# A change to a kernel

A Trainium2 kernel in raw Bass. Each change is traced through the code before it is run; then its result is given, and at the end why.

## The inputs

From the reference program:

~~~python
D_MODEL = 1024
BATCH = 1
SEQ = 128
DEPTH = 2
DEC_BATCH = 1
DEC_SEQ = 512
PAST_LEN = 128
GRID_W = 64
HEAD_DIM = 64
NA_HEADS = 8
NA_WIDTH = NA_HEADS * HEAD_DIM
FNET_GROUPS = 4
FNET_GROUP_DIM = 128
FNET_WIDTH = FNET_GROUPS * FNET_GROUP_DIM
WIN_ROWS = 8
WIN_COLS = 16
D_FF = 2816
N_SUB = 3
N_MOD = 3 * N_SUB
IN_WIDTH = 3 * NA_WIDTH + FNET_WIDTH + 2 * D_MODEL
Q_BLOCK = 128
ATTN_SCALE = HEAD_DIM ** -0.5
ALPHA = (2 * DEPTH) ** 0.25
BETA = (8 * DEPTH) ** -0.25
LN_EPS = 1e-5
NEG_INF = -1e30
kernel_name = 'hybrid_fnet_natten_macaron_deepnorm_step'
_drawn_inputs = setup_inputs
def setup_inputs(seed: int = 0) -> dict:
    key = jax.random.key(seed)
    ks = jax.random.split(key, 20)
    nrm = lambda k_, shape, s: jax.random.normal(k_, shape, jnp.float32) * s
    return {
        'x_prompt': nrm(ks[0], (BATCH, SEQ, D_MODEL), 1.0),
        'x_sample': nrm(ks[1], (DEC_BATCH, DEC_SEQ, D_MODEL), 1.0),
        'cache_k': nrm(ks[2], (DEC_BATCH, DEPTH, NA_HEADS, PAST_LEN, HEAD_DIM), 1.0),
        'cache_v': nrm(ks[3], (DEC_BATCH, DEPTH, NA_HEADS, PAST_LEN, HEAD_DIM), 1.0),
        'c': nrm(ks[4], (DEC_BATCH, D_MODEL), 1.0),
        'c_ctx': nrm(ks[5], (D_MODEL,), 1.0),
        'w_ada': nrm(ks[6], (DEPTH, D_MODEL, N_MOD * D_MODEL), 0.5 * D_MODEL ** -0.5),
        'b_ada': nrm(ks[7], (DEPTH, N_MOD * D_MODEL), 0.01),
        'ln_g': 1.0 + nrm(ks[8], (DEPTH, N_SUB, D_MODEL), 0.01),
        'ln_b': nrm(ks[9], (DEPTH, N_SUB, D_MODEL), 0.01),
        'w_ff1_up': nrm(ks[10], (DEPTH, D_MODEL, 2 * D_FF), D_MODEL ** -0.5),
        'w_ff1_down': nrm(ks[11], (DEPTH, D_FF, D_MODEL), BETA * D_FF ** -0.5),
        'w_in': nrm(ks[12], (DEPTH, D_MODEL, IN_WIDTH), D_MODEL ** -0.5),
        'rpb': nrm(ks[13], (DEPTH, NA_HEADS, 2 * WIN_ROWS - 1, 2 * WIN_COLS - 1), 0.02),
        'w_fourier': nrm(ks[14], (DEPTH, FNET_WIDTH, D_MODEL), BETA * FNET_WIDTH ** -0.5),
        'w_na_out': nrm(ks[15], (DEPTH, NA_WIDTH, D_MODEL), BETA * NA_WIDTH ** -0.5),
        'w_out': nrm(ks[16], (DEPTH, D_MODEL, D_MODEL), BETA * D_MODEL ** -0.5),
        'w_ff2_up': nrm(ks[17], (DEPTH, D_MODEL, 2 * D_FF), D_MODEL ** -0.5),
        'w_ff2_down': nrm(ks[18], (DEPTH, D_FF, D_MODEL), BETA * D_FF ** -0.5),
    }
def setup_inputs(seed=0):
    import zlib
    import numpy as np
    out = dict(_drawn_inputs(seed))
    spreads = {}
    factors = {'cache_k': 8.0, 'cache_v': 8.0, 'b_ada': 4.264, 'rpb': 8.0, 'w_na_out': 3.68}
    for name, (base, spread) in spreads.items():
        noise = np.random.default_rng([zlib.crc32(name.encode()), seed]).standard_normal(out[name].shape)
        drawn = base * np.exp(spread * noise) if base else spread * noise
        out[name] = __import__('jax').numpy.asarray(drawn.astype(out[name].dtype))
    for name, factor in factors.items():
        out[name] = (out[name] * factor).astype(out[name].dtype)
    return out
~~~

## The kernel

This version passes the check below. Parts that the changes do not touch are left out, as marked.

~~~python
import numpy as np
from contextlib import ExitStack
import concourse.bass as bass
import concourse.mybir as mybir
F32 = mybir.dt.float32
F32R = mybir.dt.float32r
BF16 = mybir.dt.bfloat16
ALU = mybir.AluOpType
ACT = mybir.ActivationFunctionType
AX_X = mybir.AxisListType.X
P = 128
D = 1024
KD = D // P
DEPTH = 2
LAT, CTX = 512, 128
T = LAT + CTX
HT = T // 2
# ... lines 18 to 20 left out
GRID_W, ROWS = 64, LAT // 64
WIN = 16
# ... lines 23 to 28 left out
QTILE = 16
# ... lines 30 to 38 left out
ADA_SUB = 3 * KD
TILES = 94
# ... lines 41 to 43 left out
FIRST_ADA = 2 * KD
EARLY = 4
class Count:
    def __init__(self, sem, per_layer, first=0):
        self.sem, self.per_layer, self.first = sem, per_layer, first
        self.base, self.n = first, 0
    def at(self, back=0):
        return self.base + (self.n - back)
# ... lines 52 to 54 left out
def over(eng, trips, steps, body, met):
# ... lines 56 to 63 left out
    for (c, base, n), (_, s) in zip(kept, steps):
        c.base, c.n = base, n + trips * s
def check_counts(counts):
    for c in counts:
        assert c.at() == c.first + DEPTH * c.per_layer, (c.sem, c.at(), c.first, c.per_layer)
def build(nc, a):
    ctx = ExitStack()
    with ctx:
        def sb(name, shape, dt=F32):
            return ctx.enter_context(nc.sbuf_tensor(name, shape, dt))
        def sem(name):
            return ctx.enter_context(nc.semaphore(name))
        X = sb("X", [P, KD, T])
        Uh = sb("Uh", [P, KD, T], F32R)
        Ul = sb("Ul", [P, KD, T], F32R)
# ... lines 79 to 81 left out
        ada_w = sb("ada_w", [P, 2, D])
        junk = sb("junk", [P, D], BF16)
        csilu = sb("csilu", [P, 2, D])
# ... lines 85 to 92 left out
        bada = sb("bada", [P, (1 + DEPTH * 3) * ADA_SUB])
        mods = [sb(f"mods{s}", [P, 2, ADA_SUB]) for s in range(3)]
        acc4 = sb("acc4", [P, 2, 2])
        lnm = sb("lnm", [P, 2, 2, KD])
# ... lines 97 to 100 left out
        def at(name, off, shape, dt=F32):
            size = 4 * int(np.prod(shape[1:]))
            assert off + size <= zone_bytes, (name, off + size)
            return nc.alloc_sbuf_tensor_at(name, shape, dt, offset=z0 + off)
# ... lines 105 to 109 left out
        u32 = at("u32", 35840, [P, 4, HT])
        sq = at("sq", 40960, [P, 4, HT])
        total = at("total", 46080, [P, 2, HT])
        sqtotal = at("sqtotal", 48640, [P, 2, HT])
        def spare(name, hi, lo):
            return at(name + "_hi", hi, [P, 16, P], F32R), at(name + "_lo", lo, [P, 16, P], F32R)
        spare_f = spare("spare_f", 5120, 13312)
# ... lines 117 to 128 stand in the diff
        G = at("G", 19456, [P, 4, ROWS, TW])
        ckT = at("ckT", 25600, [P, 4, P])
        mask = at("mask", 27648, [P, 3, 256])
        stat = at("stat", 30720, [P, 8, 4])
        pr = at("pr", 33280, [P, 3, 384])
# ... lines 134 to 147 left out
        Yh = at("Yh", 20480, [P, 4, T], F32R)
        Yl = at("Yl", 30720, [P, 4, T], F32R)
        Mh = at("Mh", 51200, [P, KD, T], F32R)
        Ml = at("Ml", 71680, [P, KD, T], F32R)
        sig = at("sig", 40960, [P, 4, 2, HT])
# ... lines 153 to 162 stand in the diff
            return psum[:, 2 + i % 2, lo:hi]
        def head_out(i):
            return psum[:, 4 + i % 2, 0:HD]
        def piece_out(f, w):
            return psum[:, 6 + f % 2, 0:w]
# ... lines 168 to 172 left out
        s_cst = sem("const_loaded")
# ... lines 174 to 176 left out
        s_wsplit = sem("w_split")
        s_wstart = sem("w_tile_started")
        s_aload = [sem(f"ada_loaded{s}") for s in range(2)]
        s_adone = sem("ada_chunk_done")
        s_ada0 = [sem(f"first_ada_loaded{k}") for k in range(KD)]
# ... lines 182 to 187 stand in the diff
        s_init = sem("constants_ready")
        s_full = sem("psum_full")
        s_free = sem("psum_free")
        s_func = sem("function_done")
        s_h = sem("hidden_ready")
# ... lines 193 to 195 left out
        s_u = sem("u_ready")
# ... lines 197 to 228 left out
        def make(which, **other):
            per = dict(PER_LAYER)
            sems = dict(
                tile=s_wstart, use=s_free, full=s_full, func=s_func, h=s_h, mods=s_mods, u32=s_u32,
                sum=s_sum, added=s_added, sqsum=s_sqsum, var=s_var, std=s_std, u=s_u, mean=s_mean, xc=s_xc, sq=s_sq, xn=s_xn, y=s_y, att=s_att, max=s_max,
                sc=s_sc, exp=s_exp, of=s_of, fill=s_fill, fev=s_fev, pt=s_pt, ptc=s_ptc, o=s_o, mix=s_mix, mrg=s_mrg,
                kv=s_kv, ada=s_adone, dve=s_dve, wraw=s_wload[0], whi=s_whi)
            first = dict(use=4, tile=1, ada=1, u=2 * KD, u32=2 * KD, mrg=4) | other
            return {k: Count(sems[k], per[k], first.get(k, 0)) for k in which}
        @block.sync
# ... lines 239 to 255 stand in the diff
            sp.dma_start(cst[:, :, :], a["dft_small"]).then_inc(s_cst, 16)
            for t in range(2, 20):
                sp.wait_ge(s_wsplit, t - 1)
                sp.dma_start(w_raw[:, t % 2, :, :], a["wstream"][t]).then_inc(s_wload[t % 2], 16)
                if t >= 4:
                    c = t - 4
                    for r in range(ROWS):
                        src = a["rpb"][:, ROWS - 1 - r:2 * ROWS - 1 - r, QTILE - 1 - c:QTILE - 1 - c + TW]
                        sp.dma_start(a["gath"][:, c * ROWS + r, :, :], src).then_inc(s_gath, 16)
            with sp.Fori(10, DEPTH * TILES // 2) as j:
                for s in range(2):
                    sp.wait_ge(s_wsplit, j * 2 + (s - 1))
                    sp.dma_start(w_raw[:, s, :, :], a["wstream"][j * 2 + s]).then_inc(s_wload[s], 16)
            for h in range(2):
                for k in range(KD):
                    cols = slice(h * HT, (h + 1) * HT)
                    sp.wait_ge(s_y, DEPTH * PER_LAYER["y"] - 2 * KD + (h * KD + k + 1))
                    sp.dma_start(a["yT"][k][:, cols], X[:, k, cols]).then_inc(s_out, 16)
            sp.wait_ge(s_out, 16 * 2 * KD)
        @block.tensor
        def _(pe):
# ... lines 277 to 279 left out
            def products(out, left, right, first, last):
                (lh, ll), (rh, rl) = left, right
                pe.matmul(out, lh, rh, start=first, stop=False)
                pe.matmul(out, lh, rl, start=False, stop=False)
                return pe.matmul(out, ll, rh, start=False, stop=last)
            def take(spare=None):
                pe.wait_ge(s_wsplit, tile.at())
                tile.next()
                if spare is not None:
                    return spare
                slot[0] ^= 1
                return w_hi[:, slot[0] ^ 1, :, :], w_lo[:, slot[0] ^ 1, :, :]
            def started(mm, tiles=1):
                mm.then_inc(s_wstart, tiles)
            class Tiles:
                def __init__(self):
                    self.left = 0
                def block(self, n=1):
                    if self.left == 0:
                        self.now = take()
# ... lines 300 to 308 left out
            def next_use():
                pe.wait_ge(s_free, use.at(3))
                use.next()
                use_no[0] += 1
                return use_no[0] - 1
# ... lines 314 to 373 left out
            def down(nk, mh, ml, n0, n1, tiles, ready=None):
                for n in range(n0, n1):
                    u = next_use()
                    mm = stationary(tiles, [bank(u, h, 0, HT) for h in range(2)],
# ... lines 378 to 385 left out
            def u_ready(h, k):
                pe.wait_ge(s_u, C["u"].at() + (h * KD + k + 1))
            def both(tiles, h, per_k):
                us = [next_use() for _ in tiles]
                for k in range(KD):
                    u_ready(h, k)
                    for u, t in zip(us, tiles):
                        for b in range(2):
                            wh, wl = [w[:, b * KD + k, :] for w in t]
                            rh, rl = half(Uh, Ul, h)(k)
# ... lines 396 to 404 left out
            def one(t, h, begun=0, between=None):
                u = next_use()
                for b in range(2):
                    for k in range(KD):
                        wh, wl = [w[:, b * KD + k, :] for w in t]
                        rh, rl = half(Uh, Ul, h)(k)
                        out = bank(u, b, 0, HT)
                        m1 = pe.matmul(out, wh, rh, start=(k == 0), stop=False)
                        if begun and (b, k) == (0, 0):
                            started(m1, begun)
                        pe.matmul(out, wh, rl, start=False, stop=False)
                        mm = pe.matmul(out, wl, rh, start=False, stop=(k == KD - 1))
                filled(mm)
            def first_up():
                tiles = [take(), take()]
                both(tiles, 0, started)
                un = next_use()
                mean_of(un)
                late = [take(spare_f)]
                one(late[0], 0)
                variance_of(un)
                late.append(take(spare_h))
                one(late[1], 0)
                both(tiles, 1, None)
                one(late[0], 1, 2)
# ... lines 430 to 435 stand in the diff
                        rh, rl = half(Uh, Ul, h)(k)
                        out = bank(u, b, 0, HT)
                        m1 = pe.matmul(out, wh, rh, start=(k == 0), stop=False)
                        if (t, h, b, k) == (tiles[0], 0, 0, 0):
                            started(m1)
                        pe.matmul(out, wh, rl, start=False, stop=False)
# ... lines 442 to 469 stand in the diff
                else:
                    opening()
                for group, size in enumerate(GROUPS):
                    def up(i):
                        tiles = Tiles()
                        for m in range(2):
                            pair = tiles.block(16)
                            for h in range(2):
                                u = next_use()
                                for b in range(2):
                                    for k in range(KD):
                                        wh, wl = [w[:, b * KD + k, :] for w in pair]
                                        rh, rl = half(Uh, Ul, h)(k)
                                        out = bank(u, b, 0, HT)
                                        m1 = pe.matmul(out, wh, rh, start=(k == 0), stop=False)
                                        tiles.started(m1)
# ... lines 486 to 495 left out
                down_halves(size, Hh, Hl, lambda h, k: hidden_ready(k), [spare_f])
            def attention(hh):
# ... lines 498 to 502 left out
                for i in range(N + 3):
                    if i < N:
# ... lines 505 to 513 left out
                        if j < QB:
# ... lines 515 to 517 left out
                            mm = pe.matmul(psum[:, i % 2, 256:384], q, ckT[po:po + HD, 2 * hh + hp, :],
# ... lines 519 to 576 left out
            def fourier_pieces():
                held = {}
                def token_piece(t):
# ... lines 580 to 583 left out
                    for k in range(KD):
                        uh, ul = Uh[:, k, t * P:(t + 1) * P], Ul[:, k, t * P:(t + 1) * P]
# ... lines 586 to 608 left out
                def context_channels(f):
                    ch, cl = [c[:, 2:4, :] for c in (cst_h, cst_l)]
                    for g in range(2):
                        fh, fl = [x[:, 4, g * P:(g + 1) * P] for x in (Fh, Fl)]
                        mm = products(psum[:, 6 + f % 2, 256 * g:256 * g + 256], (fh, fl), (ch, cl), True, True)
# ... lines 614 to 620 left out
                def piece(f, stored):
# ... lines 622 to 624 left out
                        return wave_piece(f, f - 5, stored)
                    if f in (7, 9):
                        return wave_piece(f, (f - 7) // 2, stored)
                    if f in (8, 10):
                        return channel_piece(f, (f - 8) // 2, stored)
                    if f == 11:
# ... lines 631 to 637 stand in the diff
                mean_of(un)
                v_tile = take(spare_v)
                for t in range(2):
                    token_use(t, v_tile)
                variance_of(un)
                both(tiles, 1, None)
# ... lines 644 to 647 left out
                tiles = Tiles()
                for m in range(4):
                    if m == 2:
                        attention_stored()
                    u = next_use()
                    filled(stationary(tiles, [bank(u, h, 0, HT) for h in range(2)],
                                      [half(Uh, Ul, h) for h in range(2)], KD))
                v_tile = take()
# ... lines 656 to 658 left out
                for c in range(4):
                    if c == 2:
                        attention_stored()
                    u = next_use()
# ... lines 663 to 667 left out
                def gates(i):
                    tiles = Tiles()
                    for pair in range(2):
                        for m in range(2):
                            blk = tiles.block(16)
                            for h in range(2):
                                u = next_use()
                                for b in range(2):
                                    for k in range(KD):
                                        wh, wl = [w[:, b * KD + k, :] for w in blk]
                                        rh, rl = half(Uh, Ul, h)(k)
                                        out = bank(u, b, 0, HT)
                                        m1 = pe.matmul(out, wh, rh, start=(k == 0), stop=False)
                                        tiles.started(m1)
# ... lines 682 to 684 left out
                        blk = tiles.block(16)
                        if pair == 0:
                            pe.wait_ge(s_mix, C["mix"].at())
                        for m in range(2):
                            for h in range(2):
                                u = next_use()
                                for b, src in enumerate(((Yh, Yl), (Oh, Ol))):
                                    for k in range(4):
# ... lines 693 to 696 left out
                                        tiles.started(m1)
# ... lines 698 to 701 left out
                merged = C["mrg"].at()
                C["mrg"].next(2 * KD)
                def merged_ready(h, k):
                    pe.wait_ge(s_mrg, merged + (2 * k + 1 if h == 0 else 2 * KD))
                down_halves(KD, Mh, Ml, merged_ready, spare_o)
# ... lines 707 to 713 stand in the diff
            variance_of(un)
            assert slot[0] == 0
            check_counts(C.values())
        @block.scalar
        def _(act):
            C = make("use full func mods u32 u xc sq added var std xn y att max exp pt ptc o mrg ada kv wraw whi".split())
            use = C["use"]
            w_slot, raw_slot = [0], [0]
            def round_tile(back=0, spare=None):
                r = raw_slot[0]
                raw_slot[0] ^= 1
                if r == 0:
                    C["wraw"].next(16)
                act.wait_ge(s_wload[r], C["wraw"].at())
                C["whi"].next()
                act.wait_ge(s_wstart, C["whi"].at(back))
                if spare is None:
                    hi = w_hi[:, w_slot[0], :, :]
                    w_slot[0] ^= 1
                else:
                    hi = spare[0][:, :, :]
                act.activation(hi, w_raw[:, r, :, :], ACT.Copy).then_inc(s_whi, 1)
            def down_tiles(with_ada):
                def trip(i):
                    round_tile()
                    if with_ada:
                        ada_pair()
                    round_tile()
                over(act, 2, [(C["wraw"], 16), (C["whi"], 2)] + [(C["ada"], 2)] * with_ada, trip, act_met)
            def load_ada(chunk, s):
                act.dma_start(ada_w[:, s, :], a["ada"][chunk]).then_inc(s_aload[s], 16)
            def ada_pair():
                for s in (1, 0):
                    c = C["ada"].at()
                    if not isinstance(c, int):
                        c = act.snap(c)
                    act.wait_ge(s_adone, c)
                    load_ada(c + FIRST_ADA, s)
                    C["ada"].next()
            def squares(h):
                for k in range(KD):
# ... lines 755 to 757 left out
                    act.activation(sq[:, k % 4, :], X[:, k, h * HT:(h + 1) * HT], ACT.Square).then_inc(s_sq, 1)
# ... lines 759 to 766 left out
            def finish(l, s, h, between=None):
                for k in range(KD):
                    act.wait_ge(s_xn, C["xn"].next())
                    C["u32"].next()
                    if (l, s) != (DEPTH - 1, 2):
                        act.wait_ge(s_u, C["u"].at() + (h * KD + k - 3))
# ... lines 773 to 776 left out
                        act.wait_ge(s_u32, C["u32"].at())
                    col = l * (3 * KD) + (s * KD + k)
                    act.activation(X[:, k, h * HT:(h + 1) * HT], X[:, k, h * HT:(h + 1) * HT], ACT.Identity,
# ... lines 780 to 785 left out
            def last_products(l, s, spares, more):
                round_tile()
                for i, spare in enumerate(spares):
                    round_tile(1 + i, spare)
                skip(KD // 2 + 1)
                squares(0)
                if more:
                    round_tile(len(spares))
                deviation(use_no[0], 0)
                if more:
                    round_tile(len(spares))
                act.wait_ge(s_mods, C["mods"].next())
# ... lines 798 to 804 left out
            def gate_half():
                u = use_no[0]
                act.wait_ge(s_full, C["full"].next())
                act.wait_ge(s_free, use.at(1))
                act.activation(sg[:, u % 2, :], bank(u, 1, 0, HT), ACT.Silu).then_inc(s_func, 1)
                C["func"].next()
                use.next()
                use_no[0] += 1
            def first_up(l, s):
                prev = (l, s - 1) if s else (l - 1, 2)
                round_tile(1, spare_f)
                squares(1)
                round_tile(2, spare_h)
                gate_half()
                gate_half()
                deviation(use_no[0], 1)
                finish(*prev, 1, {5: [gate_half]})
                for _ in range(3):
                    gate_half()
                round_tile(1)
                ada_pair()
                gate_half()
                gate_half()
# ... lines 828 to 884 stand in the diff
                    first_up(l, s)
                else:
                    opening()
                for group, size in enumerate(GROUPS):
                    def up(i):
                        for e in range(4):
                            if e % 2 == 0:
                                round_tile()
                            gate_half()
                            if e == 0:
                                ada_pair()
                    start = use_no[0]
                    n = size // 2 - (EARLY // 2 if group == 0 else 0)
                    over(act, n, [(use, 4), (C["full"], 4), (C["func"], 4), (C["ada"], 2), (C["wraw"], 16),
# ... lines 899 to 903 left out
                    if group == 1:
                        ada_pair()
                last_products(l, s, [spare_f], not (s and l == DEPTH - 1))
            def attention():
                for i in range(N + 2):
# ... lines 909 to 914 left out
                    if 2 <= i:
# ... lines 916 to 920 left out
                        act.activation(PT[:, b % 3, 0:w], turned(b, 0, w), ACT.Copy).then_inc(s_ptc, 1)
                        C["ptc"].next()
                    if i in (1, 8, 12):
                        round_tile()
                C["o"].next(3)
                use_no[0] += -use_no[0] % 4
            def value_copies(t):
                act.wait_ge(s_full, C["full"].next())
                if t < 3:
                    i = act.activation(V[0:64, 4 + t, :], bank(use_no[0], 0, 0, 256, 64, 128), ACT.Copy)
                if 0 < t < 4:
                    i = act.activation(V[64:128, 3 + t, :], bank(use_no[0], 0, 0, 256, 0, 64), ACT.Copy)
# ... lines 933 to 949 left out
            def mixing(l):
# ... lines 951 to 1010 left out
        def _(dve):
# ... lines 1012 to 1015 left out
            def low_tile(spare=None):
                r = raw_slot[0]
                raw_slot[0] ^= 1
                if spare is None:
                    hi, lo = w_hi[:, w_slot[0], :, :], w_lo[:, w_slot[0], :, :]
                    w_slot[0] ^= 1
                else:
                    hi, lo = [w[:, :, :] for w in spare]
                dve.wait_ge(s_whi, C["whi"].next())
                dve.tensor_tensor(lo, w_raw[:, r, :, :], hi.bitcast(F32), ALU.subtract).then_inc(s_wsplit, 1)
# ... lines 1026 to 1035 left out
            def ada_pair(target, where, loaded, at=None):
                for s in range(2):
                    dve.wait_ge(s_aload[s], loaded)
                    link(dve.tensor_tensor_reduce(junk[:, :], ada_w[:, s, :], csilu[:, 0, :], 1.0, 0.0, ALU.mult,
                                                  ALU.add, acc4[:, 0, s:s + 1]))
                    i = dve.tensor_tensor_reduce(junk[:, :], ada_w[:, s, :], csilu[:, 1, :], 1.0, 0.0,
                                                 ALU.mult, ALU.add, acc4[:, 1, s:s + 1])
                    i.then_inc(s_adone, 1)
                    C["ada"].next()
                    dve.wait_ge(s_adone, C["ada"].at())
                link(dve.tensor_copy(target[:, :, bass.ds(where, 2)], acc4[:, :, :]))
# ... lines 1047 to 1052 left out
            def finish_mods(m, q, ln=None):
# ... lines 1054 to 1065 left out
                dve.wait_ge(s_mods, C["mods"].at())
            def split_u(h, k):
                dve.wait_ge(s_u32, C["u32"].next())
                cols = slice(h * HT, (h + 1) * HT)
# ... lines 1070 to 1093 left out
            def centre(u, h):
# ... lines 1095 to 1099 left out
                def add(k):
# ... lines 1101 to 1135 left out
            def last_products(l, s, next_q, spares, more, places):
# ... lines 1137 to 1149 left out
                between = {k: [lambda pair=pair: add_pair(mods[s], 1, pair)] for pair, k in zip((1, 2), places)}
                if more:
                    between[0] = [low_tile]
                normalise(0, between, not more)
                add_pair(mods[s], 1, 3)
            def down(m, n_of, count, ada):
                for n in range(count):
                    if n % 2 == 0:
                        low_tile()
                    if n == 1 and ada is not None:
                        ada()
# ... lines 1161 to 1163 left out
                    for h in range(2):
                        for lo, hi, v in SEGS[h]:
                            x = X[:, bass.ds(n_of(n), 1), lo:hi].rearrange("p a n -> p (a n)")
                            g = m[:, v, bass.ds(n_of(n) + 2 * KD, 1)]
                            i = dve.scalar_tensor_tensor(x, bank(u, h, lo - h * HT, hi - h * HT), g, x,
                                                         ALU.mult, ALU.add)
                    free(i)
            def down_loop(m, ada=None):
                start = use_no[0]
                over(dve, 2, [(use, 4), (C["full"], 4), (C["whi"], 2)]
                     + ([(C["ada"], 2), (C["dve"], 3)] if ada else []),
                     lambda i: down(m, lambda n: i * 4 + n, 4, (lambda: ada(i)) if ada else None), dve_met)
                use_no[0] = start + KD
            def evacuate(at, h):
                u = use_no[0]
                b = u % 2
                dve.wait_ge(s_func, C["func"].next())
                C["full"].next()
                free(dve.tensor_tensor(hf[:, b, :], sg[:, b, :], bank(u, 0, 0, HT), ALU.mult))
                dve.wait_ge(s_free, use.at())
                hh, hl = [t[:, at, h * HT:(h + 1) * HT] for t in (Hh, Hl)]
                if not isinstance(at, int):
                    hh, hl = [t.rearrange("p a n -> p (a n)") for t in (hh, hl)]
                link(dve.tensor_copy(hh, hf[:, b, :]))
                mark(dve.tensor_tensor(hl, hf[:, b, :], hh.bitcast(F32), ALU.subtract), "h")
            def first_up(chunks):
                low_tile(spare_f)
                centre(use_no[0] + 2, 1)
                low_tile(spare_h)
                evacuate(0, 0)
                evacuate(1, 0)
                normalise(1, {5: [lambda: evacuate(2, 0)]})
                evacuate(3, 0)
                evacuate(0, 1)
                evacuate(1, 1)
                low_tile()
                chunks(0)(0)
                evacuate(2, 1)
# ... lines 1202 to 1258 stand in the diff
                dve.wait_ge(s_cst, 64)
                dve.tensor_copy(cst_h[:, :, :], cst[:, :, :])
                dve.tensor_copy(lng0[:, :], lng[:, :])
                dve.tensor_copy(lnb0[:, :], lnb[:, :]).then_inc(s_init, 1)
                dve.wait_ge(s_init, 3)
                dve.tensor_tensor(cst_l[:, :, :], cst[:, :, :], cst_h[:, :, :].bitcast(F32), ALU.subtract)\
                    .then_inc(s_init, 1)
                n = (DEPTH * 3 - 1) * KD
                dve.tensor_scalar(lng[:, 0:n], lng[:, 0:n], ALPHA, None, ALU.mult)
                dve.tensor_scalar(lnb[:, 0:n], lnb[:, 0:n], ALPHA, None, ALU.mult)
                dve.tensor_scalar(X[:, :, :], X[:, :, :], ALPHA, None, ALU.mult).then_inc(s_scaled, 1)
                dve.wait_ge(s_scaled, 1)
            def ffn(l, s):
                nxt = (s + 1) % 3
                base = C["ada"].n - l * (3 * ADA_SUB)
                def chunks(first):
                    target, col = (mods[s], 2 * KD + first) if first < KD else (mods[nxt], first - KD)
                    return lambda i: ada_pair(target, i * 2 + col, loads(l, base + first, i))
# ... lines 1277 to 1281 left out
                for group, size in enumerate(GROUPS):
                    done = EARLY * (group == 0)
                    more_chunks = chunks(chunk)
                    def up(i):
                        for m in range(2):
                            low_tile()
                            for h in range(2):
                                evacuate(bass.ds(i * 2 + (m + done), 1), h)
# ... lines 1290 to 1293 left out
                    over(dve, n, [(use, 4), (C["full"], 4), (C["func"], 4), (C["h"], 4), (C["ada"], 2),
# ... lines 1295 to 1297 left out
                    if group == 0:
                        finish_gate(mods[s], l * (3 * ADA_SUB) + (s * ADA_SUB + 2 * KD), 0.5)
                    if group < 2:
                        down_loop(mods[s], chunks(chunk) if s == 0 else None)
# ... lines 1302 to 1305 left out
                last_products(l, s, l * (3 * ADA_SUB) + (s + 1) * ADA_SUB, [spare_f], not (s and l == DEPTH - 1),
# ... lines 1307 to 1309 left out
            def attention(hh):
                recip_at, bias_at = {}, {}
                for i in range(N + 4):
# ... lines 1313 to 1330 left out
                    if 0 <= head < 4 and kind < 3:
# ... lines 1332 to 1334 left out
                        dve.tensor_tensor(bm[:, kind, 0:256].rearrange("p (t r) -> p t r", r=ROWS),
                                          mask[:, kind, :].rearrange("p (t r) -> p t r", r=ROWS), g,
                                          ALU.subtract).then_inc(s_dve, 1)
# ... lines 1338 to 1382 left out
            def mixing(l):
# ... lines 1384 to 1458 left out
            dve.memset(epsc[:, :], LN_EPS).then_inc(s_init, 1)
# ... lines 1460 to 1469 left out
PER_LAYER = dict(
# ... lines 1471 to 1473 left out
    ada=3 * ADA_SUB, dve=423, wraw=8 * TILES, whi=TILES)
def block(w, k, m):
    return w[k * P:(k + 1) * P, m * P:(m + 1) * P]
def weight_stream(w):
    deg = 2 * np.pi / LAT
    tok = (np.arange(LAT) % ROWS) * GRID_W + np.arange(LAT) // ROWS
    ang = deg * ((tok[:, None] * tok[None, :]) % LAT)
    waves = [(f(ang) / np.sqrt(LAT * P)).astype(np.float32).reshape(4, P, LAT).transpose(1, 0, 2).reshape(P, 16, P)
             for f in (np.cos, np.sin)]
    tiles = []
    def blocks(bs):
        for i in range(0, len(bs), 16):
            tiles.append(np.stack(bs[i:i + 16], axis=1))
    def ffn(up, dn):
        first = 0
        for size in GROUPS:
            for m in range(first, first + size):
                blocks([block(up, k, c) for c in (m, FF // P + m) for k in range(KD)])
            blocks([block(dn, k, n) for n in range(KD) for k in range(first, first + size)])
            first += size
    def columns(wi, lo):
        tiles.append(wi[:, lo:lo + 256].reshape(KD, P, 256).transpose(1, 0, 2).reshape(P, 16, P))
    for l in range(DEPTH):
        ffn(w["w_ff1_up"][l], w["w_ff1_down"][l])
        wi = w["w_in"][l]
        for hh in range(2):
# ... lines 1500 to 1503 left out
            tiles.extend(waves)
# ... lines 1505 to 1511 left out
    assert len(tiles) == DEPTH * TILES
    return np.stack(tiles)
def window_masks():
    out = np.zeros((P, 3, WCOLS, ROWS), np.float32)
    for kind, j in ((0, 0), (1, 1), (2, 3)):
        for c in range(QTILE):
            first = min(max(QTILE * j + c - WIN // 2, 0), GRID_W - WIN)
            for t in range(WCOLS):
                if not first <= KEY0[j] + t < first + WIN:
                    out[c * ROWS:(c + 1) * ROWS, kind, t, :] = MASKED
    return out.reshape(P, 3, WCOLS * ROWS)
def small_waves():
    ang = 2 * np.pi / P * (np.outer(np.arange(P), np.arange(P)) % P)
    return np.stack([np.cos(ang), -np.sin(ang), np.cos(ang) / P, np.sin(ang) / P], axis=1).astype(np.float32)
OUTS = {"yT": (KD, P, T), "new_k": (2 * DEPTH, P, 2, P), "new_v": (2 * DEPTH, P, 256)}
def arrays_of(x):
    lat = x["x_sample"][0].reshape(ROWS, GRID_W, D).transpose(1, 0, 2).reshape(LAT, D)
    tokens = np.concatenate([lat, x["x_prompt"][0]], axis=0)
# ... lines 1530 to 1539 stand in the diff
        "lng": np.ascontiguousarray(x["ln_g"].reshape(DEPTH * 3 * KD, P).T),
        "lnb": np.ascontiguousarray(x["ln_b"].reshape(DEPTH * 3 * KD, P).T),
        "rpb": np.pad(x["rpb"].reshape(DEPTH * HEADS, 2 * ROWS - 1, 2 * WIN - 1), ((0, 0), (0, 0), (16, 17))),
        "ck": np.ascontiguousarray(ck), "cv": np.ascontiguousarray(cv),
        "dft_small": small_waves(), "eye": np.eye(P, dtype=np.float32), "mask": window_masks(),
    }
# ... lines 1546 to 1552 left out
def outputs_of(r):
    y = np.asarray(r["yT"]).reshape(D, T).T
    y_s = y[:LAT].reshape(GRID_W, ROWS, D).transpose(1, 0, 2).reshape(1, LAT, D)
    y_p = y[LAT:].reshape(1, CTX, D)
    nk = np.asarray(r["new_k"]).reshape(DEPTH, 2, 2, HD, 2, P).transpose(0, 1, 4, 2, 5, 3)
    nv = np.asarray(r["new_v"]).reshape(DEPTH, 2, P, 4, HD).transpose(0, 1, 3, 2, 4)
    shape = (1, DEPTH, HEADS, P, HD)
    return tuple(np.ascontiguousarray(v) for v in (y_p, y_s, nk.reshape(shape), nv.reshape(shape)))
def kernel(**inputs):
    import concourse.bacc as _bacc
    from concourse.bass_utils import run_bass_kernel_spmd as _run
    arrays = arrays_of({n: np.asarray(v) for n, v in inputs.items()})
    arrays = {n: np.ascontiguousarray(v) for n, v in arrays.items()}
# ... lines 1566 to 1569 left out
~~~

## The check

Each version is built for the chip and then run in the instruction-level simulator with its race detector on. The run must end, and the outputs must be finite and agree with the reference within bounds. A version can fail by a data race, a semaphore race, a deadlock, NaN or inf, wrong values, a read of memory that it has not written, or a refusal by the build. The simulator fills memory that was never written with NaN and refuses most reads of bytes that still belong to an earlier tile. The race detector takes semaphore waits and drains, with what follows from them, as order. Queue order serves between TensorE's matmuls and transposes, except in the row-tile case below; on another engine it does not order a compute instruction's write after an earlier compute instruction's read, whatever the distance. It also counts as data races, when nothing orders them, two engines on one PSUM bank and 32-partition quadrant, reads included; two matmuls from different row tiles of one tiling mode into one bank and quadrant; and two Pool instructions in which different Q7 cores both read or both write the same 16 partitions, the cores being counted from each operand's start partition. A wait on an engine's compute instruction covers its earlier compute instructions. Most reads of SBUF or PSUM bytes last written under another tensor's name are refused, padding included.

## Change 1, to the kernel above

~~~diff
--- before.py
+++ after.py
@@ -117,12 +117,13 @@
         spare_h = spare("spare_h", 61440, 81920)
         spare_v = spare("spare_v", 66048, 76288)
         spare_o = [spare("spare_o0", 0, 8192), spare("spare_o1", 16384, 24576)]
-        craw = at("craw", 5120, [P, 2, D])
         cst = at("cst", 33792, [P, 4, P])
         warm = at("warm", 49152, [P, 1])
-        first_w = [at(f"first_w{i}", off, [P, D])[:, :] for i, off in enumerate(
-            (21504, 25600, 29696, 40960, 45056, 58880, 62976, 67072, 79360, 83456, 87552))]
-        first_w.append(ada_w[:, 1, :])
+        ccol = at("ccol", 49184, [P, KD, 2])
+        scol = at("scol", 49248, [P, KD, 2])
+        first_w = [at(f"first_w{i}", off, [P, KD, P])[:, :, :] for i, off in enumerate(
+            (21504, 25600, 29696, 40960, 45056, *range(51200, 92160, 4096)))]
+        first_w.append(ada_w[:, 1, :].rearrange("p (k n) -> p k n", k=KD))
         qT = at("qT", 0, [P, 2, T])
         kT = at("kT", 5120, [P, 2, T])
         V = at("V", 10240, [P, 9, 256])
@@ -153,10 +154,8 @@
         psum = ctx.enter_context(nc.psum_tensor("psum", [P, 8, 512], F32))
         def bank(u, b, lo, hi, p0=0, p1=P):
             return psum[p0:p1, 2 * (u % 4) + b, lo:hi]
-        def first_mods_ready(v, k):
-            if k < 2:
-                return 4 * k + 2 * v + 2
-            return 8 + 2 * (k - 1) + 2 * (KD - 2) * v
+        def first_mods(k):
+            return psum[:, 6 + k % 2, 0:4]
         def scores(i, w):
             return psum[:, i % 2, 0:w]
         def turned(i, lo, hi):
@@ -182,6 +181,9 @@
         s_craw = [sem(f"c_loaded{v}") for v in range(2)]
         s_bada = sem("bada_loaded")
         s_csilu = sem("csilu_done")
+        s_ccol = sem("c_columns_loaded")
+        s_scol = sem("c_columns_silu")
+        s_fsum = sem("first_mods_summed")
         s_first = sem("first_mods")
         s_fu = sem("first_u_rounded")
         s_scaled = sem("x_scaled")
@@ -239,17 +241,13 @@
         def _(sp):
             def first_block(k):
                 for j in range(2):
-                    sp.dma_start(first_w[(2 * k + j) % 12], a["ada"][j * KD + k]).then_inc(s_ada0[k], 16)
+                    sp.dma_start(first_w[2 * k + j], a["ada_first"][j * KD + k]).then_inc(s_ada0[k], 16)
                 sp.dma_start(X[:, k, :], a["xT"][k]).then_inc(s_x[k], 16)
-            for k in range(2):
-                first_block(k)
+            first_block(0)
             for s in range(2):
                 sp.dma_start(w_raw[:, s, :, :], a["wstream"][s]).then_inc(s_wload[s], 16)
-            for k in range(2, 6):
+            for k in range(1, KD):
                 first_block(k)
-            sp.wait_ge(s_first, first_mods_ready(1, 1))
-            first_block(6)
-            first_block(7)
             sp.dma_start(ident[:, :], a["eye"]).then_inc(s_cst, 16)
             sp.dma_start(lng[:, :], a["lng"]).then_inc(s_cst, 16)
             sp.dma_start(lnb[:, :], a["lnb"]).then_inc(s_cst, 16)
@@ -430,6 +428,17 @@
                 one(late[1], 1, 1)
                 C["u"].next(2 * KD)
             def opening():
+                def mods_of(k):
+                    pe.wait_ge(s_ada0[k], 32)
+                    if k == 0:
+                        pe.wait_ge(s_scol, 1)
+                    if k >= 2:
+                        pe.wait_ge(s_first, k - 1)
+                    for j in range(2):
+                        for c in range(KD):
+                            mm = pe.matmul(first_mods(k)[:, 2 * j:2 * j + 2], first_w[2 * k + j][:, c, :], scol[:, c, :],
+                                           start=(c == 0), stop=(c == KD - 1))
+                    mm.then_inc(s_fsum, 1)
                 def block_products(t, u, h, k):
                     for b in range(2):
                         wh, wl = [w[:, b * KD + k, :] for w in t]
@@ -442,28 +451,26 @@
                         mm = pe.matmul(out, wl, rh, start=False, stop=(k == KD - 1))
                     if k == KD - 1:
                         filled(mm)
+                mods_of(0)
+                mods_of(1)
                 tiles = [take(), take()]
-                us = [next_use(), next_use()]
+                us = [next_use() for _ in range(3)]
                 for k in range(KD):
-                    if k == 4:
-                        tiles.append(take(spare_f))
-                        us.append(next_use())
-                        for j in range(4):
-                            block_products(tiles[2], us[2], 0, j)
-                    u_ready(0, k)
-                    for t, u in zip(tiles, us):
-                        block_products(t, u, 0, k)
-                us = [next_use() for _ in tiles]
-                for k in range(KD):
-                    u_ready(1, k)
-                    for t, u in zip(tiles, us):
-                        block_products(t, u, 1, k)
+                    if 1 <= k < KD - 1:
+                        mods_of(k + 1)
+                    pe.wait_ge(s_u, C["u"].at() + (2 * k + 1))
+                    block_products(tiles[0], us[0], 0, k)
+                    block_products(tiles[1], us[1], 0, k)
+                    pe.wait_ge(s_u, C["u"].at() + (2 * k + 2))
+                    block_products(tiles[0], us[2], 1, k)
+                one(tiles[1], 1)
+                late = take(spare_f)
+                one(late, 0, 2)
+                one(late, 1)
                 late = take(spare_h)
-                one(late, 0, 2)
-                one(late, 1, 1)
+                one(late, 0, 1)
+                one(late, 1)
                 C["u"].next(2 * KD)
-                pe.wait_ge(s_init, 4)
-                pe.wait_ge(s_cst, 64)
             def ffn(pending):
                 if pending:
                     first_up()
@@ -631,7 +638,10 @@
                         return context_channels(f)
                     return context_tokens(f, stored)
                 return piece
-            def mixing():
+            def mixing(first):
+                if first:
+                    pe.wait_ge(s_init, 4)
+                    pe.wait_ge(s_cst, 64)
                 tiles = [take(), take()]
                 both(tiles, 0, started)
                 un = next_use()
@@ -707,7 +717,7 @@
             pe.sem_inc(s_wstart, 1)
             for l in range(DEPTH):
                 ffn(l > 0)
-                mixing()
+                mixing(l == 0)
                 ffn(True)
             un = next_use()
             mean_of(un)
@@ -828,57 +838,50 @@
                 ada_pair()
             def opening():
                 def first_input(h, k):
-                    i = h * KD + k
-                    act.wait_ge(s_first, first_mods_ready(h, k))
+                    i = 2 * k + h
                     if h == 0:
                         act.wait_ge(s_x[k], 16)
+                        act.wait_ge(s_first, k + 1)
                     if i >= 4:
                         act.wait_ge(s_u, i - 3)
                     for lo, hi, v in SEGS[h]:
-                        q = act.activation(u32[:, k % 4, lo - h * HT:hi - h * HT], X[:, k, lo:hi],
+                        q = act.activation(u32[:, i % 4, lo - h * HT:hi - h * HT], X[:, k, lo:hi],
                                            ACT.Identity, bias=mods[0][:, v, k:k + 1],
                                            scale=mods[0][:, v, KD + k:KD + k + 1])
                     q.then_inc(s_u32, 1)
                     act.wait_ge(s_u32, i + 1)
-                    act.activation(Uh[:, k, h * HT:(h + 1) * HT], u32[:, k % 4, :], ACT.Copy).then_inc(s_fu, 1)
-                for v in range(2):
-                    act.dma_start(craw[:, v, :], a["c" if v == 0 else "c_ctx"].partition_broadcast(P))\
-                        .then_inc(s_craw[v], 16)
-                    if v == 0:
-                        act.dma_start(bada[:, :], a["bada"]).then_inc(s_bada, 16)
+                    act.activation(Uh[:, k, h * HT:(h + 1) * HT], u32[:, i % 4, :], ACT.Copy).then_inc(s_fu, 1)
+                act.dma_start(ccol[:, :, :], a["ccol"]).then_inc(s_ccol, 16)
+                act.dma_start(bada[:, :], a["bada"]).then_inc(s_bada, 16)
                 act.wait_ge(s_init, 1)
                 act.activation(warm[:, :], epsc[:, :], ACT.Silu)
+                act.wait_ge(s_ccol, 16)
+                act.activation(scol[:, :, :], ccol[:, :, :], ACT.Silu).then_inc(s_scol, 1)
+                for h in range(2):
+                    first_input(h, 0)
+                round_tile()
+                round_tile(1)
+                for k in range(1, KD):
+                    for h in range(2):
+                        first_input(h, k)
+                    if k == 4:
+                        for v in range(2):
+                            act.dma_start(csilu[:, v, :], a["c" if v == 0 else "c_ctx"].partition_broadcast(P))\
+                                .then_inc(s_craw[v], 16)
+                round_tile(2, spare_f)
+                for _ in range(3):
+                    gate_half()
+                round_tile(2, spare_h)
+                load_ada(FIRST_ADA, 0)
                 for v in range(2):
                     act.wait_ge(s_craw[v], 16)
-                    act.activation(csilu[:, v, :], craw[:, v, :], ACT.Silu).then_inc(s_csilu, 1)
-                first_input(0, 0)
-                round_tile()
-                first_input(0, 1)
+                    act.activation(csilu[:, v, :], csilu[:, v, :], ACT.Silu).then_inc(s_csilu, 1)
+                gate_half()
                 round_tile(1)
-                first_input(0, 2)
-                first_input(0, 3)
-                act.wait_ge(s_csilu, 2)
-                round_tile(2, spare_f)
-                for k in range(4, KD):
-                    first_input(0, k)
-                for k in range(3):
-                    first_input(1, k)
                 gate_half()
-                gate_half()
-                for k in range(3, 6):
-                    first_input(1, k)
-                gate_half()
-                for k in range(6, KD):
-                    first_input(1, k)
-                act.wait_ge(s_first, first_mods_ready(1, KD - 1))
-                round_tile(2, spare_h)
-                load_ada(FIRST_ADA, 0)
+                ada_pair()
                 for _ in range(3):
                     gate_half()
-                round_tile(1)
-                ada_pair()
-                gate_half()
-                gate_half()
                 ada_pair()
             def ffn(l, s):
                 if l or s:
@@ -1202,57 +1205,40 @@
                 evacuate(3, 1)
                 chunks(2)(0)
             def opening(chunks):
-                taken = [0]
-                def first_mod(v, k):
+                def first_mod(k):
+                    dve.wait_ge(s_fsum, k + 1)
                     for j in range(2):
-                        if taken[0]:
-                            dve.wait_ge(s_first, taken[0])
-                        start_at = (bada[:, k:k + 1], lnm[:, 0, 0, k:k + 1])[j]
-                        dve.tensor_tensor_reduce(junk[:, :], first_w[(2 * k + j) % 12], csilu[:, v, :], 1.0, start_at,
-                                                 ALU.mult, ALU.add, mods[0][:, v, j * KD + k:j * KD + k + 1])\
-                            .then_inc(s_first, 1)
-                        taken[0] += 1
-                def first_low(h, k):
-                    cols = slice(h * HT, (h + 1) * HT)
-                    dve.wait_ge(s_fu, h * KD + k + 1)
-                    dve.tensor_tensor(Ul[:, k, cols], u32[:, k % 4, :], Uh[:, k, cols].bitcast(F32), ALU.subtract)\
-                        .then_inc(s_u, 1)
+                        i = dve.tensor_scalar(mods[0][:, :, j * KD + k], first_mods(k)[:, 2 * j:2 * j + 2],
+                                              (bada[:, k:k + 1], lnm[:, 0, 0, k:k + 1])[j], None, ALU.add)
+                    i.then_inc(s_first, 1)
+                def first_low(k):
+                    for h in range(2):
+                        cols = slice(h * HT, (h + 1) * HT)
+                        dve.wait_ge(s_fu, 2 * k + h + 1)
+                        dve.tensor_tensor(Ul[:, k, cols], u32[:, (2 * k + h) % 4, :], Uh[:, k, cols].bitcast(F32),
+                                          ALU.subtract).then_inc(s_u, 1)
                 dve.wait_ge(s_bada, 16)
                 dve.tensor_scalar(lnm[:, 0, 0, :], bada[:, KD:2 * KD], 1.0, None, ALU.add).then_inc(s_init, 1)
                 dve.wait_ge(s_init, 2)
-                for k in range(2):
-                    dve.wait_ge(s_ada0[k], 32)
-                    for v in range(2):
-                        dve.wait_ge(s_csilu, v + 1)
-                        first_mod(v, k)
+                first_mod(0)
+                first_low(0)
                 low_tile()
                 low_tile()
-                for k in range(KD):
-                    if k >= 2:
-                        dve.wait_ge(s_ada0[k], 32)
-                        first_mod(0, k)
-                    if k >= 1:
-                        first_low(0, k - 1)
-                    if k == 4:
-                        low_tile(spare_f)
-                first_low(0, KD - 1)
-                first_low(1, 0)
-                first_low(1, 1)
-                for k in range(2, KD):
-                    first_mod(1, k)
-                    first_low(1, k)
-                    if k == 2:
-                        evacuate(0, 0)
-                        evacuate(1, 0)
-                    if k == 5:
-                        evacuate(2, 0)
-                dve.wait_ge(s_first, taken[0])
+                for k in range(1, KD):
+                    first_mod(k)
+                    first_low(k)
                 dve.sem_inc(s_adone, 1)
+                low_tile(spare_f)
+                evacuate(0, 0)
+                evacuate(1, 0)
+                evacuate(0, 1)
                 low_tile(spare_h)
-                for m in range(3):
-                    evacuate(m, 1)
+                evacuate(1, 1)
+                evacuate(2, 0)
                 low_tile()
+                dve.wait_ge(s_csilu, 2)
                 chunks(0)(0)
+                evacuate(2, 1)
                 evacuate(3, 0)
                 evacuate(3, 1)
                 chunks(2)(0)
@@ -1530,10 +1516,13 @@
     ck = x["cache_k"][0].reshape(DEPTH, 4, 2, P, HD).transpose(0, 2, 4, 1, 3).reshape(DEPTH, P, 4, P)
     cv = x["cache_v"][0].reshape(DEPTH, 2, 4, P, HD).transpose(0, 1, 3, 2, 4).reshape(2 * DEPTH, P, 256)
     ada = x["w_ada"].transpose(0, 2, 1).reshape(DEPTH * 3 * ADA_SUB, P, D)
+    ada_first = x["w_ada"][0][:, 0:FIRST_ADA * P].reshape(KD, P, FIRST_ADA, P).transpose(2, 1, 0, 3)
     bada = x["b_ada"].reshape(DEPTH * 3 * ADA_SUB, P)
     return {
         "xT": np.ascontiguousarray(tokens.T).reshape(KD, P, T),
         "c": x["c"][0], "c_ctx": x["c_ctx"],
+        "ccol": np.ascontiguousarray(np.stack([x["c"][0], x["c_ctx"]]).reshape(2, KD, P).transpose(2, 1, 0)),
+        "ada_first": np.ascontiguousarray(ada_first),
         "wstream": weight_stream(x),
         "ada": np.concatenate([ada, np.zeros((FIRST_ADA + 1, P, D), np.float32)]),
         "bada": np.ascontiguousarray(np.concatenate([bada, np.zeros((ADA_SUB, P), np.float32)]).T),
~~~

### Trace

1. Hunks in diff order.
   - Allocation: `craw` goes. `ccol` (49184) and `scol` (49248) arrive. `first_w` becomes 15 zone tiles `[P, KD, P]` plus `ada_w[:, 1, :]`.
   - `first_mods(k)` is `psum[:, 6 + k % 2, 0:4]`, replacing `first_mods_ready`.
   - Semaphores `s_ccol`, `s_scol`, `s_fsum` are added.
   - SP: 16 blocks come from `ada_first` with no wait.
   - PE: `mods_of`, a new product order, and waits on `s_init`/`s_cst` moved to `mixing(first)`.
   - ACT: `i = 2 * k + h`, u32 slot `i % 4`, `csilu` in place, new gate order.
   - DVE: `first_mod`, `first_low`, new evacuation order.
   - Host: `ccol` and `ada_first`.

2. Zone bytes. Tiles 21504, 25600, 29696 end at 33792, where `cst` starts and runs to 35840. `u32` takes 4*320*4 = 5120 bytes, to 40960. Tiles 40960 and 45056 end at 49152. `warm` is 49152..49156, `ccol` 49184..49248, `scol` 49248..49312. `range(51200, 92160, 4096)` gives 10 tiles ending at 92160, the end of `Ml` (71680 + 20480), so the bound holds. The count is 3+2+10+1 = 16, and `2*k + j` reaches 15. None of these overlap each other.

3. Do `first_w` bytes meet `spare_h` (61440, 81920) or the hidden tensors, whose lines are left out? ACT writes `spare_h` hi and the first `sg` after `first_input(0, 7)` waited for `s_first` 8. DVE gives 8 only after `dve.wait_ge(s_fsum, 8)`, which follows PE's last read of `first_w`. DVE's own `evacuate` and `low_tile(spare_h)` come behind that same wait. This closes wherever the hidden tensors lie. `ccol`/`scol` lie inside `sqtotal` (48640..51200), whose writes come after the opening, with PE's reads of `scol` already covered by `s_fsum` 8.

4. Operands of `mods_of`. `first_w[..][:, c, :]` is [P, P] F32, `scol[:, c, :]` is [P, 2] F32, and the output is two fp32 columns in one bank. Host: `reshape(KD, P, 16, P).transpose(2, 1, 0, 3)` gives [chunk, row in block, block, column], so contraction runs over row p and block c. `ccol` is (P, KD, 2) with v last, matching columns `2*j + v`. Chunk `j*KD + k` is the same chunk as before. Does the second group's `start` destroy the first? The Trainium skill's PSUM page says the first matmul's flag clears the written bits of the bank, not the data. Group j=0 has already ended, so its two columns stay.

5. Banks 6 and 7. `mods_of(k)` for k >= 2 waits for `s_first` k-1, meaning DVE finished reading k-2 in the same bank. `then_inc` sits on the j=1 instruction and covers j=0. While DVE reads k, PE writes k+1 in the other bank. Uses 0, 1, 2 hold banks 0..5. Use 3 (`one(tiles[1], 1)`) takes banks 6 and 7: PE has by then waited for `s_u` 16, given by `first_low(7)` after `first_mod(7)` and its PSUM reads. No conflict.

6. DVE `first_mod`: `in0` is [P, 2] PSUM, the scalar is a [P, 1] SBUF column, and the output is a stepped [P, 2] of `mods[0]`. `bada` is behind `s_bada` 16, and `lnm` behind `s_init` 2. The old self-waits on `s_first` are gone. Is a later write of `lnm` or `mods[0]` left unordered? `first_low(7)` waits for `s_fu` 15, given by ACT after it waited for `s_first` 8. That wait brings all of `first_mod` into DVE's past.

7. u32 ring. i=0..3 fill slots 0..3. i=4 (k=2, h=0) waits for `s_u` 1, from the DVE read of i=0, itself after ACT's copy of i=0. i=15 waits for 12, the read of i=11, slot 3. DVE reads slot `(2k+h) % 4` after `s_fu` 2k+h+1. PE waits for 2k+1 and 2k+2. The next `finish` at k=0 waits for 16+0-3 = 13, the read of i=12 in slot 0; k=1 waits for 14, slot 1. The old and new slot orders meet correctly. Only h=0 waits for `s_x`/`s_first`, and h=1 of the same k follows those waits on ACT.

8. Deadlock in the first trips? PE `mods_of(0)` needs `s_ada0[0]` 32 and `s_scol` 1; `mods_of(1)` needs only its DMAs. DVE `first_mod(0)`, ACT inputs 0 and 1, and `first_low(0)` proceed. ACT rounds tiles 0 and 1, and DVE splits them. PE `take` passes. At k=1, `mods_of(2)` needs `s_first` 1. At k=6, `mods_of(7)` needs `s_first` 6, given before `first_low(5)`. At k=7 PE needs `s_u` 15 and 16, which need nothing from PE later than `s_fsum` 8. No cycle.

9. Weight tiles. `s_wstart` is 1, then 2 at tile 0's first matmul. ACT: tile 2 wants 3-2 = 1, tile 3 wants 4-2 = 2, tile 4 wants 5-1 = 4, tile 5 wants 6. PE: `one(late, 0, 2)` makes 4 after all products of tiles 0 and 1, so tile 4 may overwrite slot 0. `one(late, 0, 1)` makes 5, and tile 4's start makes 6. The total is four started tiles, as the count needs. SP loads tile 4 after `s_wsplit` 3, which `low_tile(spare_f)` gives.

10. Uses. PE fill order: u0 (tile 0, h0), u1 (tile 1, h0), u2 (tile 0, h1), u3 (tile 1, h1), u4, u5 (tile 2), u6, u7 (tile 3). DVE evacuates (0,0), (1,0), (0,1), (1,1), (2,0), (2,1), (3,0), (3,1), a match. ACT gates number 3+1+1+3 = 8. Gate 2 needs evacuation 0, which precedes it on DVE. Evacuation 3 needs gate 3, which follows `round_tile(2, spare_h)`; that tile needs only `s_wstart` 2. Gate 4 needs u4, which needs `s_wsplit` 3. No cycle.

11. Ada chunks. `dve.sem_inc(s_adone, 1)` lost its preceding `s_first` wait. Can ACT overwrite `ada_w[:, 1]` early? The increment is sequencer-only, which the Trainium skill's PSUM page says does not signal completion of engine work. The reader, though, is PE, and DVE's `s_fsum` 8 wait precedes the increment; ACT also holds `s_first` 8. Then slot 0 holds chunk 16, and ACT's first `ada_pair` wants 1 (slot 1), then 2 (slot 0). DVE's `chunks(0)(0)` gives 2 and 3, then evacuates u5..u7. ACT's second pair wants 3 and 4, and `chunks(2)(0)` gives 4. This closes.

12. `csilu`. The DMA lands under its own name, ACT waits `s_craw[v]` 16, works in place, and DVE waits `s_csilu` 2 before its first read. DVE's later scaling of X follows `s_fu` 16, after ACT's last read. `first_low(7)` at h=1 waits for exactly 16.

13. PE waits moved to `mixing(True)`. The printed lines of the first `ffn` use weight tiles, Uh/Ul and hidden tiles; `ident`, `cst_h` and `cst_l` come after the wait at the start of `mixing`. Lines inside `ffn` are partly left out, but those printed name no constant. DVE raises `s_init` to 4 after its last opening evacuation without needing `mixing`.

14. Weighing: no fault was found. The riskiest new access is PE's use 3 writing banks 6 and 7 after DVE's reads of `first_mods`, closed by `pe.wait_ge(s_u, C["u"].at() + (2 * k + 2))` at k=7. What remains is how the unprinted lines declare the two new DRAM inputs. The forecast is that the version passes.

Verdict before the run: it passes the check (chance of passing: 88 in 100).

### Result

The version passed the check. It also gave the right result on a Trainium2 chip.

## Why change 1 passed

A near version deadlocked:

~~~text
DeadlockException: Deadlock detected!
simulate(): machine quiescent with 9 timeline(s) still parked — deadlock:
  Core 0: ACT waits for DVE, DVE waits for ACT.
  The program has branches, so an instruction said to be still to come may never run.
  Core 0: ACT is stuck at I-13364 (DMACopy, kernel.py:754): ada_chunk_done (Sem117) is 1 and must be >= 2. DVE I-23822 (ISA, kernel.py:1043) would add 1, but comes 8 instructions after I-16513, where DVE is stuck; 71 more instructions would add to it.
[cut]
~~~

From that version to this one:

~~~diff
--- before.py
+++ after.py
@@ -879,6 +879,7 @@
                 gate_half()
                 round_tile(1)
+                gate_half()
                 ada_pair()
-                for _ in range(4):
+                for _ in range(3):
                     gate_half()
                 ada_pair()
~~~

The easiest place to break was the order of gates and ada loads in `opening`. The second half of ACT's first `ada_pair()` fills slot 0 and waits for `s_adone` 2. `dve.sem_inc(s_adone, 1)` gives only 1; the next increment comes from `chunks(0)(0)`. On DVE that stands behind `evacuate(1, 1)`, `evacuate(2, 0)` and `low_tile()`. `evacuate(2, 0)` is the fifth evacuation and waits on `s_func` for the fifth gate. ACT therefore has to issue five gates before that pair. The passing code does: three in the loop, one after the `csilu` activations, and the `gate_half()` between `round_tile(1)` and `ada_pair()`. `round_tile(1)` also stands before the pair, so `low_tile()` can follow.

The near version had only four gates before the pair and four after it. Its message shows ACT at the `DMACopy` with `ada_chunk_done` at 1, needing 2, and DVE 8 instructions short of the increment. The message does not name DVE's wait; it is likely the `s_func` wait in `evacuate(2, 0)`. Moving one gate forward removes the cycle. The rule comes from the code and the message: each engine's stream is in order, so no wait may depend on an increment queued behind the other engine's wait for something that the first engine issues only after its own wait.

The second pair wants 3 and 4. `chunks(0)(0)` gives 3, and `chunks(2)(0)` gives 4 after three evacuations, matched by three gates.

The trace in hindsight. The outcome was reached with one gap. Step 10 matched gates to evacuations and step 11 matched `s_adone` values, but neither set the first `ada_pair()` against `evacuate(2, 0)`, where the near version deadlocked; step 10's "No cycle" was closed without that wait.

Step 10 is also false in "that tile needs only `s_wstart` 2": `round_tile` also waits on `s_wload[1]` for 32, and SP loads tile 3 only after `s_wsplit` 2. Both are met, so the conclusion stands.

Step 13 rested partly on left-out lines of `ffn`. The pass settles, for this run, the moved constant waits, the PSUM hand-over of banks 6 and 7, and the undeclared-looking DRAM inputs.

To carry over. When gates and buffer refills are reordered on one engine, merge them into one list with the consumer's evacuations and reductions, and check that each refill wait comes after every gate that the consumer needs before its releasing increment.
